# Prefetch order of the first product-form FFN weights, their split routes, and the pacing of the form builder

A Trainium2 kernel in Tile, reviewed for correctness before it was run.

## The reference

~~~python
import jax, jax.numpy as jnp
from jax import lax
import numpy as np
D_MODEL = 1024
BATCH = 1
SEQ = 512
DEPTH = 2
GRID_W = 64
ROPE_THETA = 10000.0
EPS = 1e-6
Q_BLOCK = 128
MLA_HEADS = 8
MLA_Q_LORA = 256
MLA_KV_LORA = 128
MLA_NOPE = 64
MLA_ROPE = 32
MLA_V = 64
MLA_QK = MLA_NOPE + MLA_ROPE
GQA_HEADS = 8
GQA_KV_HEADS = 2
GQA_HEAD_DIM = 64
POOL_WINDOWS = (2, 4, 8, 16)
POOL_GROUPS = 4
POOL_GROUP = 128
POOL_WIDTH = POOL_GROUPS * POOL_GROUP
N_BRANCH = 3
MLA_OUT = MLA_HEADS * MLA_V
GQA_OUT = GQA_HEADS * GQA_HEAD_DIM
D_FF = 2816
CONV_W = 3
IN_SIZES = (MLA_Q_LORA, MLA_KV_LORA, MLA_ROPE,
            GQA_HEADS * GQA_HEAD_DIM, GQA_KV_HEADS * GQA_HEAD_DIM, GQA_KV_HEADS * GQA_HEAD_DIM,
            POOL_WIDTH, N_BRANCH * D_MODEL)
IN_WIDTH = (MLA_Q_LORA + MLA_KV_LORA + MLA_ROPE
            + (GQA_HEADS + 2 * GQA_KV_HEADS) * GQA_HEAD_DIM
            + POOL_WIDTH + N_BRANCH * D_MODEL)
kernel_name = 'hybrid_mla_gqa_pool_convffn_encoder'
def rms_norm(x, g):
    xf = x.astype(jnp.float32)
    y = xf * lax.rsqrt(jnp.mean(xf * xf, axis=-1, keepdims=True) + EPS)
    return (y * g.astype(jnp.float32)).astype(x.dtype)
def split_columns(y, sizes):
    out, start = [], 0
    for n in sizes:
        out.append(y[..., start:start + n])
        start += n
    return out
def axial_rope_tables(seq_len, rot_dim):
    rows = seq_len // GRID_W
    row_idx = jnp.repeat(jnp.arange(rows, dtype=jnp.float32), GRID_W)
    col_idx = jnp.tile(jnp.arange(GRID_W, dtype=jnp.float32), rows)
    n_axis = rot_dim // 4
    inv_freq = ROPE_THETA ** (-jnp.arange(n_axis, dtype=jnp.float32) / n_axis)
    ang = jnp.concatenate([row_idx[:, None] * inv_freq, col_idx[:, None] * inv_freq], axis=-1)
    return jnp.cos(ang), jnp.sin(ang)
def apply_rope(x, cos, sin):
    half = x.shape[-1] // 2
    x1, x2 = x[..., :half], x[..., half:]
    c = cos[None, :, None, :].astype(x.dtype)
    s = sin[None, :, None, :].astype(x.dtype)
    return jnp.concatenate([x1 * c - x2 * s, x1 * s + x2 * c], axis=-1)
def block_attention(q, k, v):
    b, s, h, dk = q.shape
    g = k.shape[2]
    rep = h // g
    dv = v.shape[-1]
    scale = dk ** -0.5
    nb = s // Q_BLOCK
    qb = q.reshape(b, nb, Q_BLOCK, g, rep, dk).transpose(1, 0, 2, 3, 4, 5)
    def one_block(qi):
        sc = jnp.einsum('bqgrd,bkgd->bgrqk', qi, k, preferred_element_type=jnp.float32) * scale
        p = jax.nn.softmax(sc, axis=-1).astype(v.dtype)
        return jnp.einsum('bgrqk,bkgv->bqgrv', p, v)
    out = lax.map(one_block, qb)
    return out.transpose(1, 0, 2, 3, 4, 5).reshape(b, s, h, dv)
def mla_branch(c_q, c_kv, k_rope_raw, q_norm_g, w_uq, kv_norm_g, w_ukv, qh_g, kh_g, cos, sin):
    b, s, _ = c_q.shape
    q = (rms_norm(c_q, q_norm_g) @ w_uq).reshape(b, s, MLA_HEADS, MLA_QK)
    kv = (rms_norm(c_kv, kv_norm_g) @ w_ukv).reshape(b, s, MLA_HEADS, MLA_NOPE + MLA_V)
    k_nope, v = kv[..., :MLA_NOPE], kv[..., MLA_NOPE:]
    k_rope = jnp.broadcast_to(k_rope_raw[:, :, None, :], (b, s, MLA_HEADS, MLA_ROPE))
    k = jnp.concatenate([k_nope, k_rope], axis=-1)
    q = rms_norm(q, qh_g)
    k = rms_norm(k, kh_g)
    q = jnp.concatenate([q[..., :MLA_NOPE], apply_rope(q[..., MLA_NOPE:], cos, sin)], axis=-1)
    k = jnp.concatenate([k[..., :MLA_NOPE], apply_rope(k[..., MLA_NOPE:], cos, sin)], axis=-1)
    o = block_attention(q, k, v)
    return o.reshape(b, s, MLA_OUT)
def gqa_branch(q_raw, k_raw, v_raw, qn_g, kn_g, cos, sin):
    b, s, _ = q_raw.shape
    q = q_raw.reshape(b, s, GQA_HEADS, GQA_HEAD_DIM)
    k = k_raw.reshape(b, s, GQA_KV_HEADS, GQA_HEAD_DIM)
    v = v_raw.reshape(b, s, GQA_KV_HEADS, GQA_HEAD_DIM)
    q = apply_rope(rms_norm(q, qn_g), cos, sin)
    k = apply_rope(rms_norm(k, kn_g), cos, sin)
    o = block_attention(q, k, v)
    return o.reshape(b, s, GQA_OUT)
def pool_branch(p, w_pool, pool_scale):
    b, s, _ = p.shape
    pg = p.reshape(b, s, POOL_GROUPS, POOL_GROUP)
    pf = pg.astype(jnp.float32)
    csum = jnp.concatenate([jnp.zeros((b, 1, POOL_GROUPS, POOL_GROUP), jnp.float32),
                            jnp.cumsum(pf, axis=1)], axis=1)
    t = jnp.arange(s)
    means = []
    for gi, w in enumerate(POOL_WINDOWS):
        lo = jnp.clip(t - w // 2, 0, s)
        hi = jnp.clip(t + w - w // 2, 0, s)
        cg = csum[:, :, gi]
        total = jnp.take(cg, hi, axis=1) - jnp.take(cg, lo, axis=1)
        means.append(total / (hi - lo).astype(jnp.float32)[None, :, None])
    pooled = jnp.stack(means, axis=2)
    mixed = (pooled - pf).astype(p.dtype)
    y = jnp.einsum('bsgc,gcd->bsgd', mixed, w_pool).reshape(b, s, POOL_WIDTH)
    return y * pool_scale
def depthwise_conv(u, w, bias):
    c = u.shape[-1]
    y = lax.conv_general_dilated(u, w[:, None, :], window_strides=(1,),
                                 padding=[(CONV_W // 2, CONV_W // 2)],
                                 dimension_numbers=('NWC', 'WIO', 'NWC'),
                                 feature_group_count=c)
    return y + bias
def setup_inputs(seed: int = 0) -> dict:
    key = jax.random.key(seed)
    ks = jax.random.split(key, 24)
    f32 = jnp.float32
    def dense(k, shape, fan_in):
        return jax.random.normal(k, shape, f32) * (fan_in ** -0.5)
    def gain(k, shape):
        return 1.0 + 0.1 * jax.random.normal(k, shape, f32)
    L = DEPTH
    conv_center = jnp.zeros((CONV_W, 1), f32).at[CONV_W // 2].set(1.0)
    return {
        'x': jax.random.normal(ks[0], (BATCH, SEQ, D_MODEL), f32),
        'attn_norm_g': gain(ks[1], (L, D_MODEL)),
        'w_in': dense(ks[2], (L, D_MODEL, IN_WIDTH), D_MODEL),
        'mla_q_norm_g': gain(ks[3], (L, MLA_Q_LORA)),
        'mla_w_uq': dense(ks[4], (L, MLA_Q_LORA, MLA_HEADS * MLA_QK), MLA_Q_LORA),
        'mla_kv_norm_g': gain(ks[5], (L, MLA_KV_LORA)),
        'mla_w_ukv': dense(ks[6], (L, MLA_KV_LORA, MLA_HEADS * (MLA_NOPE + MLA_V)), MLA_KV_LORA),
        'mla_q_head_g': gain(ks[7], (L, MLA_QK)),
        'mla_k_head_g': gain(ks[8], (L, MLA_QK)),
        'gqa_q_head_g': gain(ks[9], (L, GQA_HEAD_DIM)),
        'gqa_k_head_g': gain(ks[10], (L, GQA_HEAD_DIM)),
        'pool_w': dense(ks[11], (L, POOL_GROUPS, POOL_GROUP, POOL_GROUP), POOL_GROUP),
        'pool_scale': gain(ks[12], (L, POOL_WIDTH)),
        'w_branch_mla': dense(ks[13], (L, MLA_OUT, D_MODEL), MLA_OUT),
        'w_branch_gqa': dense(ks[14], (L, GQA_OUT, D_MODEL), GQA_OUT),
        'w_branch_pool': dense(ks[15], (L, POOL_WIDTH, D_MODEL), POOL_WIDTH),
        'w_out': dense(ks[16], (L, D_MODEL, D_MODEL), D_MODEL),
        'ffn_norm_g': gain(ks[17], (L, D_MODEL)),
        'ffn_w_up': dense(ks[18], (L, D_MODEL, 2 * D_FF), D_MODEL),
        'ffn_conv_w': conv_center[None] + 0.3 * jax.random.normal(ks[19], (L, CONV_W, 2 * D_FF), f32),
        'ffn_conv_b': 0.01 * jax.random.normal(ks[20], (L, 2 * D_FF), f32),
        'ffn_w_down': dense(ks[21], (L, D_FF, D_MODEL), D_FF),
    }
def reference(x, attn_norm_g, w_in, mla_q_norm_g, mla_w_uq, mla_kv_norm_g, mla_w_ukv,
              mla_q_head_g, mla_k_head_g, gqa_q_head_g, gqa_k_head_g, pool_w, pool_scale,
              w_branch_mla, w_branch_gqa, w_branch_pool, w_out, ffn_norm_g, ffn_w_up,
              ffn_conv_w, ffn_conv_b, ffn_w_down):
    b, s, d = x.shape
    cos_m, sin_m = axial_rope_tables(s, MLA_ROPE)
    cos_g, sin_g = axial_rope_tables(s, GQA_HEAD_DIM)
    for l in range(DEPTH):
        h = rms_norm(x, attn_norm_g[l])
        proj = h @ w_in[l]
        c_q, c_kv, k_rope, gq, gk, gv, pool_in, gate_logits = split_columns(proj, IN_SIZES)
        o_mla = mla_branch(c_q, c_kv, k_rope, mla_q_norm_g[l], mla_w_uq[l], mla_kv_norm_g[l],
                           mla_w_ukv[l], mla_q_head_g[l], mla_k_head_g[l], cos_m, sin_m)
        o_gqa = gqa_branch(gq, gk, gv, gqa_q_head_g[l], gqa_k_head_g[l], cos_g, sin_g)
        o_pool = pool_branch(pool_in, pool_w[l], pool_scale[l])
        gates = jax.nn.sigmoid(gate_logits.astype(jnp.float32)).astype(x.dtype).reshape(b, s, N_BRANCH, d)
        merged = (gates[:, :, 0] * (o_mla @ w_branch_mla[l])
                  + gates[:, :, 1] * (o_gqa @ w_branch_gqa[l])
                  + gates[:, :, 2] * (o_pool @ w_branch_pool[l]))
        x = x + merged @ w_out[l]
        hf = rms_norm(x, ffn_norm_g[l])
        u = depthwise_conv(hf @ ffn_w_up[l], ffn_conv_w[l], ffn_conv_b[l])
        u_gate, u_val = u[..., :D_FF], u[..., D_FF:]
        x = x + (jax.nn.silu(u_gate) * u_val) @ ffn_w_down[l]
    return x
_drawn_inputs = setup_inputs
def setup_inputs(seed=0):
    import zlib
    import numpy as np
    out = dict(_drawn_inputs(seed))
    spreads = {}
    factors = {'mla_q_norm_g': 7.654,
     'mla_kv_norm_g': 4.207,
     'mla_q_head_g': 6.963,
     'mla_k_head_g': 6.554,
     'gqa_q_head_g': 8.0,
     'gqa_k_head_g': 8.0,
     'ffn_conv_b': 5.543}
    for name, (base, spread) in spreads.items():
        noise = np.random.default_rng([zlib.crc32(name.encode()), seed]).standard_normal(out[name].shape)
        drawn = base * np.exp(spread * noise) if base else spread * noise
        out[name] = __import__('jax').numpy.asarray(drawn.astype(out[name].dtype))
    for name, factor in factors.items():
        out[name] = (out[name] * factor).astype(out[name].dtype)
    return out
~~~

## The kernel before

This version passed the check below.

Parts that the change does not touch are left out, as marked.

~~~python
import heapq
from contextlib import ExitStack
import numpy as np
import concourse.bass as bass
import concourse.tile as tile
from concourse import mybir
from concourse._compat import with_exitstack
F32 = mybir.dt.float32
F32R = mybir.dt.float32r
I32 = mybir.dt.int32
AF = mybir.ActivationFunctionType
ALU = mybir.AluOpType
AX = mybir.AxisListType
PSUM = bass.MemoryType.PSUM
P = 128
T = 512
D = 1024
KC = D // P
L = 2
EPS = 1e-6
GRID_W = 64
D_FF = 2816
FC = D_FF // P
WINDOWS = (2, 4, 8, 16)
SLOT = 512
NSLOT = 47
WIDE = 528
NWIDE = 5
RAW = 3
ALONE = 8
EXTRA = (("q", 2, (2, 5)), ("n", 2, (6, 7)), ("v", 1, (1, 3)))
SOONER = {1: 3 * KC, 0: 6 * KC}
LAG = {2: 1, 1: 4, 0: 8}
PRO = 0.47
MID = 5
PRE_A = 16
PRE_B = 8
LA, LAP, LAF = 3, 4, 6
SIZES = (6, 5, 4, 4, 3)
PLACE = {1: 0, 2: 5, 3: 0}
KEEP = 2
PACE_H, PACE_F = 1.9, 1.0
FORMS = ("11", "12", "1", "22", "2", "4", "3")
SPOTS = ("22", "2", "4", "3")
END = object()
RSQRT_BITS = 1597463007.0
SLACK = 35
PLAN = {"gqa": (-4.2, -1.0, -0.2, 0.0, 0.65, 2.411, 4.57, 32.003),
        "mla": (-6.2, -2.9, -1.0, 0.1, 0.64, 1.678, 1.82, 35.5)}
D_ROW, D_OUT, D_IN, D_LAT = 3.4, 3.2, 4.0, 6.0
D_SUM = 2.0
D_ISSUE, D_ADD = 0.9, 4.5
REST = 0.4
W_BIAS = 2.54
C_BIAS = 0.2
PRM_AG, PRM_FG, PRM_PS, PRM_CQ, PRM_CKV = 0, 8, 16, 20, 22
PRM_W0 = 23
PRM_W1 = PRM_W0 + 2 * FC
PRM_W2 = PRM_W1 + 2 * FC
PRM_B = PRM_W2 + 2 * FC
PRM_MQ = PRM_B + 2 * FC
NPRM = PRM_MQ + 2
C_ID, C_CG, C_SG, C_CM, C_SM, C_EDGE, C_GRP, C_SEL = 0, 128, 384, 640, 768, 896, 960, 1088
NCST = C_SEL + 16
def _order(br):
    r, lag = [], LAG[br]
    for m in range(KC + lag):
        r += [(k, pos.index(m)) for k, b, pos in EXTRA if b == br and m in pos]
        if m < KC:
            r.append(("g", m))
        if m >= lag:
            r.append(("b", m - lag))
    return r
WIDTHS = {"g": [T, T], "b": [T], "q": [384, 384], "n": [256], "v": [256]}
UNITS = {"g": KC, "b": 4, "q": 4, "n": 2, "v": 2}
def _widths():
    r = [384] * KC + [T] * 8 + [T] * KC + [288] * MID + [T] + [288] * (KC - MID)
    for br in (2, 1, 0):
        late = []
        for k, _ in _order(br):
            if k in "nv":
                late = WIDTHS[k]
            else:
                r += WIDTHS[k][:1] + late + WIDTHS[k][1:]
                late = []
    return r + [T] * (2 * KC)
def _groups():
    e = np.cumsum(SIZES)
    return [(int(b - n), int(b)) for n, b in zip(SIZES, e)]
def _ffn():
    toks, late = [], []
    for g, (c0, c1) in enumerate(_groups()):
        dealt = len(late) - (KEEP * SIZES[g - 1] if g == len(SIZES) - 1 else 0)
        for n, c in enumerate(range(c0, c1)):
            if g == 0:
                toks += [("u", c, 0), ("u", c, 1)]
                continue
            now = late[:dealt * (n + 1) // (c1 - c0) - dealt * n // (c1 - c0)]
            late = late[len(now):]
            for f in FORMS:
                toks.append(("f", c, f))
                if f in SPOTS:
                    k = SPOTS.index(f)
                    toks += now[len(now) * k // len(SPOTS):len(now) * (k + 1) // len(SPOTS)]
        late += [("d", g, m, i) for m in range(KC) for i in range(c1 - c0)]
    return toks + late
def _layer_units():
    r = [("p", wd) for wd in _widths()]
    for tok in _ffn():
        if tok[0] == "u":
            r += [("u", T)] * 2
        elif tok[0] == "f":
            r.append(tok)
        elif (tok[2] * SIZES[tok[1]] + tok[3]) % 4 == 0:
            r.append(("u" if tok[1] < len(SIZES) - 1 else "p", T))
    return r
def _stream():
    pieces, slots, units, alone = [], [], [], []
    for kind, *u in _layer_units() * L:
        if kind == "f":
            if u[1] == FORMS[0]:
                first = len(pieces)
                for _ in range(4):
                    pieces.append((len(slots), 0, T))
                    slots.append(T)
                    alone.append(True)
            units.append((u[1], first))
            continue
        if len(slots) <= KC or alone[-1] or slots[-1] + u[0] > 1024:
            slots.append(0)
            alone.append(False)
        pieces.append((len(slots) - 1, slots[-1], u[0]))
        slots[-1] += u[0]
        units.append((kind, len(pieces) - 1))
    return pieces, slots, units, alone
class Filler:
    def __init__(self, gen, total):
        self.gen, self.total, self.done = gen, total, 0
    def step(self):
        if self.done < self.total:
            next(self.gen)
            self.done += 1
            return True
        return False
    def upto(self, target):
        while self.done < min(self.total, round(target)):
            self.step()
    def finish(self):
        self.upto(self.total)
        for _ in self.gen:
            raise AssertionError("more units than said")
class Clock:
    SEM = 0.15
    def __init__(self):
        self.now, self.n, self.heap, self.busy = 0.0, 0, [], False
        self.fin, self.free, self.ready = 0.0, {}, {}
        self.source = self.last = None
    def at(self, dt, fn):
        heapq.heappush(self.heap, (self.now + dt, self.n, fn))
        self.n += 1
    def took(self, engine, cost):
        start = self.now + (0.0 if self.source is None else 0.13 if self.source == engine else self.SEM)
        self.free[engine] = max(start, self.free.get(engine, 0.0)) + cost
        self.last = engine
        self.fin = max(self.fin, self.free[engine])
    def pop(self):
        t, _, fn = heapq.heappop(self.heap)
        keep, self.now = self.now, t
        busy, self.busy = self.busy, True
        self.fin = t
        fn()
        self.busy = busy
        self.now = keep
    def to(self, t):
        if self.busy:
            return
        while self.heap and self.heap[0][0] <= max(t, self.now):
            self.pop()
        self.now = max(t, self.now)
    def done(self, *key):
        self.ready[key] = self.fin + self.SEM
    def need(self, *keys):
        for k in keys:
            while k not in self.ready:
                self.pop()
            self.to(self.ready[k])
    def has(self, *keys):
        return all(self.ready.get(k, 1e9) <= self.now for k in keys)
    def chain(self, *steps, after=0.2, pace=0.0):
        def go(n, source=None):
            if n == len(steps):
                return
            keys, fn = steps[n] if isinstance(steps[n], tuple) else ((), steps[n])
            late = [self.ready.get(k, self.now + 0.5) for k in keys]
            if late and max(late) > self.now:
                self.at(max(late) - self.now, lambda: go(n))
                return
# ... lines 198 to 202 left out
    def drain(self):
        while self.heap:
            self.pop()
class Engine:
    TABLE = {AF.Exp: 2, AF.Tanh: 2, AF.Silu: 3}
    def __init__(self, ck, eng, kind):
        self.ck, self.eng, self.kind, self.table = ck, eng, kind, 0
    def _count(self, ap, per, fixed):
        n = 1
        for d in ap.shape[1:]:
            n *= d
        self.ck.took(self.kind, fixed + per * n)
    def activation(self, out, in_, func, **k):
        t = self.TABLE.get(func)
        if t and t != self.table and not (t == 2 and func is AF.Tanh and self.table == 3):
            self.table = t
            self.ck.took(self.kind, 1.28)
        self._count(out, 0.00084, 0.09 + 0.09 * (len(k) > 0))
        return self.eng.activation(out, in_, func, **k)
    def _two(self, out, *a):
        self._count(out, *((0.14, 0.1) if ALU.pow in a else (0.002145, 0.127) if self.kind == "Pool" else (0.00105, 0.07)))
    def tensor_tensor(self, out, *a):
        self._two(out, *a)
# ... lines 226 to 232 left out
    def tensor_scalar(self, out, *a):
        self._count(out, *((0.0043, 0.2) if self.kind == "Pool" else (0.00055, 0.07)))
        return self.eng.tensor_scalar(out, *a)
    def tensor_copy(self, out, in_, psum=False):
# ... lines 237 to 248 left out
def trunk(ctx: ExitStack, tc: tile.TileContext, x, w, prm, gb, cst, out):
# ... lines 250 to 253 left out
    V, A, G = Engine(ck, nc.vector, "DVE"), Engine(ck, nc.scalar, "ACT"), Engine(ck, nc.gpsimd, "Pool")
    PE, SY = nc.tensor, nc.sync
    cp = ctx.enter_context(tc.tile_pool(name="cp", bufs=1))
    rawp = ctx.enter_context(tc.tile_pool(name="rawp", bufs=RAW))
    hlp = ctx.enter_context(tc.tile_pool(name="hlp", bufs=LA + 3))
    sp = ctx.enter_context(tc.tile_pool(name="sp", bufs=NSLOT))
    wp = ctx.enter_context(tc.tile_pool(name="wp", bufs=NWIDE))
    sm = ctx.enter_context(tc.tile_pool(name="sm", bufs=2))
    pp = ctx.enter_context(tc.tile_pool(name="pp", bufs=1, space=PSUM))
    dp = ctx.enter_context(tc.tile_pool(name="dp", bufs=1, space=bass.MemoryType.DRAM))
    uid = [0]
    def slot(name, dt=F32):
        uid[0] += 1
        t = sp.tile([P, SLOT], dt, tag="s", name=f"{name}_{uid[0]}")
        return t
    def wide(name):
        uid[0] += 1
        return wp.tile([P, WIDE], F32, tag="w", name=f"{name}_{uid[0]}")
    def small(name, shape, dt=F32, bufs=2):
        uid[0] += 1
        t = sm.tile(shape, dt, tag=name, name=f"{name}_{uid[0]}", bufs=bufs)
        return t
    nbank = {"acc": 2, "S": 1, "ST": 2, "AV": 2, "mi": 1}
    banks = {k: [0.0] * n for k, n in nbank.items()}
    def ps(tag):
        while not banks[tag]:
            ck.pop()
        ck.to(heapq.heappop(banks[tag]))
        uid[0] += 1
        t = pp.tile([P, T], F32, tag=tag, name=f"ps_{tag}_{uid[0]}", bufs=nbank[tag])
        return t
    def soonest(*tags):
        for t in tags:
            while not banks[t]:
                ck.pop()
        return min(tags, key=lambda t: banks[t][0])
    def free(tag):
        heapq.heappush(banks[tag], ck.fin + ck.SEM)
    def f(ap):
        return ap.bitcast(F32)
    pieces, swidth, units, alone = _stream()
    soff = np.concatenate([[0], np.cumsum(swidth)]) * P
    st = {"dma": 0, "split": 0, "use": 0, "ffn": False}
    raws, halves, second = {}, {}, {}
    kinds = [2 if i < KC else int(a) for i, a in enumerate(alone)]
    held, room = [0, 0, 0], [RAW, 4, KC]
    def w_dma():
        i = st["dma"]
        t = rawp.tile([P, 1024], F32, tag="raw", name=f"raw{i}") if kinds[i] == 0 else slot("raw")
        SY.dma_start(t[:, :swidth[i]], w[int(soff[i]):int(soff[i + 1])].rearrange("(p c) -> p c", p=P))
        raws[i] = t
        held[kinds[i]] += 1
        st["dma"] += 1
    def w_until(i):
        while st["dma"] <= min(i, len(swidth) - 1):
            w_dma()
    def w_free(i):
        def go():
            held[kinds[i]] -= 1
            if i < KC:
                w_until(i + RAW)
            else:
                while st["dma"] < len(swidth) and held[kinds[st["dma"]]] < room[kinds[st["dma"]]]:
                    w_dma()
        at(ck.fin - ck.now, go)
    def pair(j, own=False):
        if own:
            return slot("fh", F32R), slot("fl", F32R)
        return (hlp.tile([P, T], F32R, tag="wh", name=f"wh{j}"), hlp.tile([P, T], F32R, tag="wl", name=f"wl{j}"))
    def by_transfer(hi, lo, r):
        A.activation(hi, r, AF.Copy)
        A.activation(lo, f(hi), AF.Copy, scale=-1.0)
        ck.free["Pool"] = max(ck.free.get("Pool", 0.0), ck.fin + ck.SEM)
        ck.took("Pool", D_ISSUE)
        nc.gpsimd.dma_start(f(lo), r, accum_op=ALU.add)
        ck.fin += D_ADD
    def w_split():
        j = st["split"]
        kind, pi = units[j]
        st["split"] += 1
        if kind not in "pu":
            w_form(j, kind, pi)
            return
        sl, off, wd = pieces[pi]
        w_until(sl)
        r = raws[sl][:, off:off + wd]
        hi, lo = halves[j] = pair(j)
        ck.fin = ck.now
        if kind == "u":
            by_transfer(hi[:, :wd], lo[:, :wd], r)
        else:
            if j == 0:
                V.tensor_copy(hi[:, :wd], r)
            else:
                A.activation(hi[:, :wd], r, AF.Copy)
            e = V if j < KC + 3 else pick(W_BIAS, ck.fin + ck.SEM)
            ck.free[e.kind] = max(ck.free.get(e.kind, 0.0), ck.fin + ck.SEM)
            e.tensor_tensor(lo[:, :wd], r, f(hi[:, :wd]), ALU.subtract)
        done("w", j)
        if pi + 1 == len(pieces) or pieces[pi + 1][0] > sl:
            w_free(sl)
    def w_form(j, form, pi):
        sl = [pieces[pi + n][0] for n in range(4)]
        room[1] = ALONE if any(u[0] not in "pu" for u in units[j + 1:j + 24]) else 4
        w_until(sl[3])
        a11, a12, a21, a22 = (raws[i][:, :T] for i in sl)
        ck.fin = ck.now
        if form in ("11", "12", "22"):
            hi, lo = halves[j] = pair(j, True)
            by_transfer(hi[:, :T], lo[:, :T], {"11": a11, "12": a12, "22": a22}[form])
            done("w", j)
            return
        hi, lo = halves[j] = pair(j)
        if form == "2":
            second[pi] = slot("s2")[:, :T]
        s2 = second.get(pi)
        dst, x, y, op, keys, gone = {
            "1": (a21, a21, a22, ALU.add, [], None),
            "2": (s2, a21, a11, ALU.subtract, [("sum", pi, "1")], 0),
            "4": (a12, a12, s2, ALU.subtract, [("sum", pi, "2")], None),
            "3": (s2, a22, s2, ALU.subtract, [("sum", pi, "4"), ("form", pi, "2")], 3)}[form]
        def total():
            V.tensor_tensor(dst, x, y, op)
            done("sum", pi, form)
            if gone is not None:
                w_free(sl[gone])
        def low():
            V.tensor_tensor(lo[:, :T], dst, f(hi[:, :T]), ALU.subtract)
            done("w", j)
            done("form", pi, form)
            if form == "4":
                w_free(sl[1])
            if form == "2":
                w_free(sl[2])
        chain((keys, total), lambda: A.activation(hi[:, :T], dst, AF.Copy), low, after=0.0)
    def pick(bias, t=0.0):
        t = max(t, ck.now)
        dve, pool = (max(t, ck.free.get(e, 0.0)) for e in ("DVE", "Pool"))
        return V if dve + 0.61 + bias < pool + 1.18 else G
    def w_ahead(j):
        while st["split"] <= min(j, len(units) - 1):
            w_split()
    def wnext():
        j = st["use"]
        kinds_ = [units[min(j + i, len(units) - 1)][0] for i in (0, LAP, LAF)]
        n = LAF if any(k not in "pu" for k in kinds_) else LAP if "u" in kinds_[:2] else LA
        w_ahead(j + n if j > LA else j)
        st["use"] += 1
        need(("w", j))
        return halves.pop(j)
    def mm(o, lhsT, rhs, start, stop, again=False):
        PE.matmul(o, lhsT=lhsT, rhs=rhs, start=start, stop=stop, skip_group_check=again)
# ... lines 406 to 414 left out
    XM = cp.tile([P, KC, T], F32, tag="XM", name="XM")
    HH = cp.tile([P, KC, T], F32R, tag="HH", name="HH")
    HL = cp.tile([P, KC, T], F32R, tag="HL", name="HL")
    unit = cp.tile([P, P], F32R, tag="unit", name="unit")
    C = cp.tile([P, NCST], F32, tag="C", name="C")
    xsp = dp.tile([KC, P, T], F32, tag="xsp", name="xsp")
    ident = C[:, C_ID:C_ID + P]
    mhalf = cp.tile([P, 1], F32, tag="mhalf", name="mhalf")
    keep = cp.tile([P, 1], F32, tag="keep", name="keep")
    mp = ctx.enter_context(tc.tile_pool(name="mp", bufs=4))
    prms = []
    for l in range(L):
        t = cp.tile([P, NPRM], F32, tag=f"prm{l}", name=f"prm{l}")
        prms.append(t)
    def split(hi, lo, src, scale=None, eng=None):
        steps = []
        if scale is None:
            steps.append(lambda: A.activation(hi, src, AF.Copy))
            steps.append(lambda: (eng or V).tensor_tensor(lo, src, f(hi), ALU.subtract))
        else:
            steps.append(lambda: A.activation(hi, src, AF.Copy, scale=scale))
            steps.append(lambda: V.scalar_tensor_tensor(lo, src, scale, f(hi), ALU.mult, ALU.subtract))
        return steps
    def norm_steps(gen, kc, g, sq):
        xk = XM[:, kc, :]
        hh, hl = HH[:, kc, :], HL[:, kc, :]
        t = sq if kc == 0 or sq is None else slot("sqt")
        def hi():
            A.activation(hh, xk, AF.Copy, scale=g)
            if sq is not None:
                A.activation(t[:, :T], xk, AF.Square)
        def lo():
# ... lines 447 to 472 left out
    def norm_finish(gen, out, force=False):
        if gen not in parts or not (force or ck.ready.get(("prt", gen), 1e9) + D_SUM <= ck.now):
            return
        need(("prt", gen))
        s2 = ps("S")
        mm(s2[:, :16], C[:, C_GRP:C_GRP + P], parts.pop(gen), True, True)
        a, a4 = small("fac", [P, 16]), small("fac4", [P, 16])
        rt, rbc = out["rt"], out["rbc"] = small("rt", [P, 4]), slot("rbc")
# ... lines 481 to 490 left out
        chain(mean, lambda: G.tensor_tensor(a, a, bc(mhalf, [P, 16]), ALU.pow), tokens, rows, after=0.3)
    def copy(out, in_, psum=True, bias=C_BIAS):
        n = 1
        for d in out.shape[1:]:
# ... lines 495 to 504 left out
    def rope_steps(dst, src, cs, sn, shape, half, eng2, eng=None):
        hold = []
        def parts():
            t2 = slot("rp2")
            n = 1
            for s in shape[1:]:
                n *= s
            lead = {3: "p (a b) -> p a b", 4: "p (c a b) -> p c a b"}[len(shape)]
            t2v = t2[:, :n].rearrange(lead, **dict(zip("ba" if len(shape) == 4 else "b", (shape[-1], shape[-2]))))
            hold.append(t2v)
            one, two = (Ellipsis, slice(0, half)), (Ellipsis, slice(half, 2 * half))
            eng2.tensor_tensor(t2v[one], src[two], sn[one], ALU.mult)
            eng2.tensor_tensor(t2v[two], src[one], sn[two], ALU.mult)
            if dst is not src:
                eng2.tensor_tensor(dst, src, cs, ALU.mult)
        def add():
            if dst is src:
                V.tensor_tensor(dst, src, cs, ALU.mult)
            (eng or eng2).tensor_tensor(dst, dst, hold[0], ALU.add)
        return [parts, add]
    def layer(l, sq, xsrc):
# ... lines 526 to 529 left out
        MQ, MK = [[mp.tile([P, 4, 4, 96], F32, tag="m", name=f"{n}{l}{g}") for g in range(2)] for n in ("MQ", "MK")]
# ... lines 531 to 555 left out
        def tok_major(banks, wd, between=None):
            for kc in range(KC):
                if between and kc == MID:
                    between()
                wh, wl = wnext()
                need(("H", G1, kc))
                if st["use"] == 1:
                    for n, (x_, w_) in enumerate(((HH, wh), (HL, wh), (HH, wl))):
                        for b in range(4):
                            mm(banks[b][:, :wd], x_[:, kc, b * P:b * P + P], w_[:, :wd], n == 0, False)
                    continue
                for b in range(4):
                    bs = slice(b * P, b * P + P)
# ... lines 569 to 649 left out
        for g in range(4):
            acc = ps(ptags[g])
            for n, _ in enumerate(feat_major(acc, G1)):
                norm_finish(G1, nrm, g == 1 and n == 7)
            chain(*pool_steps(g, acc, ptags[g]))
        lat = [(slot("cth", F32R), slot("ctl", F32R)) for _ in range(3)]
        def lat_turn():
            d = dp.tile([4, P, 384], F32, tag=f"dl{l}", name=f"dl{l}")
# ... lines 658 to 679 left out
        VG, KAB = [], []
# ... lines 681 to 724 left out
        def pool_product():
            wh, wl = wnext()
            for g, tag in enumerate(qtags):
                need(("mix", l, g))
                acc = ps(tag)
                ws = slice(g * P, g * P + P)
                mm3(acc, wh[:, ws], wl[:, ws], mixed[g][0][:, :T], mixed[g][1][:, :T], True, True)
                oh, ol = slot("oph", F32R), slot("opl", F32R)
                opool[g] = (oh, ol)
# ... lines 734 to 790 left out
        def gates(br, okey, odst, mode):
            hold = {}
            def gate(m):
                tag = "AV" if br == 2 and m < 2 else "acc"
                acc = ps(tag)
                yield from feat_major(acc, G1)
# ... lines 797 to 801 left out
            def branch(m):
                acc = ps("acc")
                wh, wl = wnext()
                for kc in range(4):
# ... lines 806 to 810 left out
                    mm3(acc, wh[:, ws], wl[:, ws], oh[:, :T], ol[:, :T], kc == 0, kc == 3)
                t = hold.pop(m)
                def product():
                    dst = XM[:, m, :] if mode == "first" else t[:, :T]
# ... lines 815 to 830 left out
            for k, m in _order(br):
                if k in mla_make:
                    extra, tick, when = mla_make[k](m), 0, k
                    continue
                work = branch(m) if k == "b" else gate(m)
                more, first = True, tick
                while more:
                    n = tick - first
                    if extra and (tick % 2 == 0 if when == "q" else k == "g" and n in ((2, 6) if when == "n" else (3,))):
                        if next(extra, END) is END:
                            extra = None
                        yield
                    tick += 1
                    more = next(work, END) is not END
                    yield
        mla_make = {}
        VM = {}
# ... lines 848 to 920 left out
        def two_blocks(acc, lh, ll, wh, wl, p):
            for b in (2 * p, 2 * p + 1):
                bs, os = slice(b * P, b * P + P), slice((b % 2) * 256, (b % 2) * 256 + 256)
                mm3(acc[:, os], lh[:, bs], ll[:, bs], wh[:, :256], wl[:, :256], True, True)
        def n_out(g, p, acc):
            j = slot("mns")
# ... lines 927 to 979 left out
        def block_turn(what, h, srcs, n):
            tr, to = slot("tr"), slot("tf")
            turned[what, h] = to
            d = dp.tile([P, P * n], F32, tag=f"d{what}{l}{h}", name=f"d{what}{l}{h}")
# ... lines 984 to 997 left out
        def mla_turn(what, h):
            m = (MQ if what == "tq" else MK)[h // 4]
            chain(([("mq" if what == "tq" else "mk", l, h // 4)], lambda: None),
                  *block_turn(what, h, [(0, 4, m[:, :, h % 4, :])], 3), after=0.0)
        def attention(kind, fill, okey, odst):
            gqa = kind == "gqa"
            hs, ot = {}, []
            kd = P if gqa else 96
            def key(*k):
                return (kind, l) + k
            def t_q(h):
                if gqa:
                    return t_pair(h) if h % 2 == 0 else None
                s = hs.setdefault(h, {})
                need(("tq", l, h))
                qf = turned.pop(("tq", h))
                qa, qb = s["qa"], s["qb"] = slot("qa", F32R), slot("qb", F32R)
                def lo():
# ... lines 1016 to 1019 left out
            def t_pair(h):
                if h:
                    need(("tp", l, h))
                    tp = turned.pop(("tp", h))[:, :T]
                else:
                    tp = ps("mi")
# ... lines 1026 to 1030 left out
                for i in range(2):
# ... lines 1032 to 1037 left out
                    def lo(i=i, qa=qa, qb=qb, own=own, other=other):
                        (G if h else V).tensor_tensor(qa[other, :T], tp[own], f(qa[own, :T]), ALU.subtract)
                        if i == 1 and h == 0:
                            free("mi")
                        A.activation(qb[0:64, :T], qa[own, :T], AF.Copy)
# ... lines 1043 to 1045 left out
            def go_turn(h):
                if not gqa:
                    mla_turn("tq", h)
                    mla_turn("tk", h)
# ... lines 1050 to 1053 left out
            def t_k(h):
# ... lines 1055 to 1057 left out
                need(("tk", l, h))
                kf = turned.pop(("tk", h))
                ka, kb = s["ka"], s["kb"] = slot("kh", F32R), slot("kl", F32R)
                def hi():
# ... lines 1062 to 1068 left out
            def s_max(h, b):
                s = hs[h]
                need(key("q", h))
                if not gqa:
                    need(key("kh", h))
                if b == 0:
                    s["nm"] = small("nm", [P, 4], F32R)
                sc = ps("S")
                mm(sc, s["qa"][0:kd, b:T:4], s["ka"][0:kd, :T], True, True)
                def red():
                    V.tensor_reduce(s["nm"][:, b:b + 1], sc, AX.X, ALU.max, negate=True)
                    free("S")
                def row():
# ... lines 1082 to 1085 left out
            def probs(h, k):
                s = hs[h]
                need(key("m", h), key("q", h))
                if not gqa:
                    need(key("kl", h))
                tag = soonest("ST", "mi")
                sc = ps(tag)
                kb_ = slice(k * P, k * P + P)
                if gqa:
                    mm(sc, s["ka"][:, kb_], s["qa"][:, :T], True, False)
                    mm(sc, s["kb"][0:65, kb_], s["qb"][0:65, :T], False, True)
                else:
                    mm(sc, s["kb"][0:96, kb_], s["qa"][0:96, :T], True, False)
                    mm(sc, s["ka"][0:96, kb_], s["qb"][0:96, :T], False, False)
                    mm(sc, s["ka"][0:97, kb_], s["qa"][0:97, :T], False, True)
                ph, pl = slot("ph", F32R), slot("pl", F32R)
                s["p", k] = (ph, pl)
# ... lines 1103 to 1136 left out
            def av_lo(h, k):
                s = hs[h]
                need(key("pl", h, k))
                mm(s["av"], vals(h, k)[0], s.pop(("p", k))[1][:, :T], False, False)
            def av_rest(h):
                s = hs[h]
                need(key("t", h))
                mm(s["av"], unit, s["t"][:, :T], False, True)
                o_out(h)
            def o_out(h):
                s = hs.pop(h)
                if h % 2 == 0:
                    ot[:] = [slot("oraw"), slot("osum")]
                raw, sums = ot
                js = slice(64 * (h % 2), 64 * (h % 2) + 64)
                def in_order(o, src):
                    if not gqa or h > 1:
                        o = o.rearrange("p (b i t) -> p i b t", b=4, i=4)
                        src = src.rearrange("p (i b t) -> p i b t", b=4, i=4)
# ... lines 1156 to 1182 left out
            plan = []
            tt, tq, tk, s0, ds, ah, al, end = PLAN[kind]
            for h in range(8):
                p0 = 4.0 * (h - 1)
# ... lines 1187 to 1196 left out
            def waits(fn, h, k=None):
                if fn is go_turn:
                    return [], None
                if fn is t_q:
                    if gqa and h == 0:
                        return [("gqn", l, b) for b in range(4)], "mi"
                    return [] if gqa and h % 2 else [("tp" if gqa else "tq", l, h)], None
                if fn is t_k:
                    return [("tk", l, h)] * (not gqa), None
                if fn is s_max:
                    return [key("q", h)] + [key("kh", h)] * (not gqa), "S"
                if fn is probs:
                    return [key("m", h), key("q", h)] + [key("kl", h)] * (not gqa), ("ST", "mi")
                if fn is av_hi:
                    return [key("ph", h, k)], "AV" if k == 0 else None
                return [key("t", h)] if fn is av_rest else [key("pl", h, k)], None
            def waiting(fn, *args):
                keys, tag = waits(fn, *args)
                tags = (tag,) if isinstance(tag, str) else tag or ()
                return not ck.has(*keys) or bool(tags) and not any(banks[t] and banks[t][0] <= ck.now for t in tags)
            f0, first = fill.done, plan[0][0]
            for pos, fn, args in plan:
                target = f0 + (fill.total - f0) * min(1.0, (stretch(pos) - stretch(first)) / (end - stretch(first)))
                fill.upto(target)
                while fill.done < target + SLACK and waiting(fn, *args) and fill.step():
                    pass
                fn(*args)
            fill.finish()
        ogqa, omla = {}, {}
        def units(br):
            return sum(UNITS[k] for k, _ in _order(br))
        rest = {br: Filler(gates(br, *a), units(br)) for br, a in ((1, ("og", ogqa, "add")), (0, ("om", omla, "last")))}
        def beside(now, br):
            yield from now
# ... lines 1231 to 1233 left out
        def left(fill):
            while fill.step():
                yield
            fill.finish()
        fa = Filler(beside(gates(2, "op", opool, "first"), 1), units(2) + SOONER[1])
        fa.upto(PRE_A)
        while not ck.has(("gkn", l)) and fa.step():
            pass
        gk_turn()
        chain(rotary, lambda: V.tensor_reduce(kss, kj_, AX.X, ALU.add),
              *rope_steps(krr, krt, tabm[:, 256:384].rearrange("p (b f) -> p b f", b=4),
                          tabm[:, 384:512].rearrange("p (b f) -> p b f", b=4), [P, 4, 32], 16, G),
              lambda: done("krr", l), after=20.0)
        while not ck.has(*[("gqn", l, b) for b in range(4)]) and fa.step():
            pass
        attention("gqa", fa, "og", ogqa)
        mla_turn("tq", 0)
        mla_turn("tk", 0)
        fb = Filler(beside(left(rest[1]), 0), units(1) - SOONER[1] + SOONER[0])
        fb.upto(PRE_B)
        while not ck.has(("tq", l, 0)) and fb.step():
            pass
        attention("mla", fb, "om", omla)
# ... lines 1257 to 1274 left out
        fin = {}
        st["ffn"] = True
        groups = _groups()
        norm_begin(G2, sq)
        forms = {}
        def build_forms():
            for q in range(4):
                m = mp.tile([P, 3, T], F32R, tag="m", name=f"tf{l}{q}")
# ... lines 1283 to 1318 left out
            chain(*[z for q in range(4) for z in (lambda q=q: normed(2 * q), lambda q=q: normed(2 * q + 1), lambda q=q: sums(q))],
                  after=0.0, pace=PACE_H)
            chain(*[z for name in FORMS if name != "4" for q in range(4) for z in cut(name, q)], after=0.3, pace=PACE_F)
        chain(([("rbc", G2)], build_forms), after=3.0)
        def keep_act(c):
            g = next(i for i, (c0, c1) in enumerate(groups) if c0 <= c < c1)
            i = c - groups[g][0]
            if g in PLACE and PLACE[g] + i < KC:
                return HH[:, PLACE[g] + i, :], HL[:, PLACE[g] + i, :]
            if g < len(groups) - 1:
                return slot("ah", F32R)[:, :T], slot("al", F32R)[:, :T]
            uid[0] += 1
            return wp.tile([P, WIDE], F32R, tag="w", name=f"ah_{uid[0]}")[:, :T], slot("al", F32R)[:, :T]
        def convolve(c, part, u):
# ... lines 1333 to 1348 left out
            def prod():
                V.tensor_tensor(a[:, :T], a[:, :T], gated.pop(c)[:, :T], ALU.mult)
            return steps + [([("gate", l, c)], prod), *split(ah, al, a[:, :T], eng=G if c < SIZES[0] - 1 else V), lambda: done("act", l, c)]
        def plain(c, part):
            n = 2 * c + part
            tag = tags[n % 3]
            acc = ps(tag)
            for i, _ in enumerate(feat_major(acc, G2)):
                norm_finish(G2, fin, n == 2 and i == 6)
            u = slot("u")
            def scale():
# ... lines 1360 to 1363 left out
        def product(c, name):
# ... lines 1365 to 1379 left out
            for q in range(4):
                need(("tf", l, name, q))
                ws, d = slice(q * P, q * P + P), forms[name, q]
                mm3(o, wh[:, ws], wl[:, ws], d[:, 0:256], d[:, 256:512], q == 0 and name in ("11", "12", "1", "22"),
                    q == 3, name not in ("12", "22"))
            u, v, (sa, sb) = quad["u"], quad["v"], quad["s"]
            lo, hi = slice(0, 256), slice(256, 512)
# ... lines 1387 to 1424 left out
        def down(g, m, i):
            c0, c1 = groups[g]
            n, kc, ends = c1 - c0, c0 + i, g == len(groups) - 1
            b = m * n + i
            if b % 4 == 0:
# ... lines 1430 to 1432 left out
            need(("act", l, kc))
            if ends and last and m == KC - 1:
                if i == 0:
                    state["tail"] = []
# ... lines 1437 to 1460 left out
            steps = [resid]
            if ends and not last:
                if m == 0:
                    state["sq"] = slot("sq")
                steps += norm_steps(G2 + 1, m, prms[l + 1][:, PRM_AG + m:PRM_AG + m + 1], state["sq"])
            chain(*steps)
        for kind, *tok in _ffn():
            {"u": plain, "f": product, "d": down}[kind](*tok)
        sq = state.get("sq")
        st["ffn"] = False
# ... lines 1471 to 1485 left out
    for _ in range(8):
        PE.matmul(idle, lhsT=ones, rhs=ones[:, None, :].to_broadcast([P, 4, P]), start=True, stop=True)
    free("mi")
    for kc in range(KC):
# ... lines 1490 to 1512 left out
    ck.drain()
    assert st["use"] == len(units), st
def _blocks(wm, kcs):
    n = wm.shape[1]
# ... lines 1517 to 1519 left out
def _pack_weights(i):
    res = []
    for l in range(L):
# ... lines 1523 to 1531 left out
        res += rows(gk, gv, kr)
        res.insert(len(res) - KC + MID, i["pool_w"][l].transpose(1, 0, 2).reshape(P, T))
        uq, ukv = i["mla_w_uq"][l], i["mla_w_ukv"][l].reshape(P, 8, P)
        wb = (i["w_branch_mla"][l], i["w_branch_gqa"][l], i["w_branch_pool"][l])
# ... lines 1536 to 1552 left out
        up, dn = i["ffn_w_up"][l], i["ffn_w_down"][l]
        for kind, *tok in _ffn():
            if kind == "u":
                c, part = tok
# ... lines 1557 to 1591 left out
def _tables(rot):
# ... lines 1593 to 1597 left out
    c, s = np.cos(ang), np.sin(ang)
    def tok(a):
        return a.astype(np.float32).reshape(4, P, rot).transpose(1, 0, 2).reshape(P, 4 * rot)
    return tok(np.concatenate([c, c], axis=1)), tok(np.concatenate([-s, s], axis=1))
# ... lines 1602 to 1615 left out
def kernel(**inputs):
# ... lines 1617 to 1628 left out
    aps = {n: nc.dram_tensor(n, a.shape, mybir.dt.from_np(a.dtype), kind="ExternalInput").ap()
           for n, a in arrays.items()}
    aps["out"] = nc.dram_tensor("out", (KC, P, T), F32, kind="ExternalOutput").ap()
# ... lines 1632 to 1637 left out
~~~

## The change

The change spreads the weight loads for the first two product-form FFN chunks across the plain FFN chunks, so eight standalone 512-wide loads arrive before the products begin. `_layer_units` emits `("q",)` markers, which `_stream` turns into early slots that the first two `"11"` forms then claim. One plain weight unit in four is split by a direct subtraction instead of an accumulating DMA, which relieves the DMA path. The activation-side forms are built at a faster pace so that they are ready when the products start.

~~~diff
--- before.py
+++ after.py
@@ -38,9 +38,9 @@
 LA, LAP, LAF = 3, 4, 6
 SIZES = (6, 5, 4, 4, 3)
 PLACE = {1: 0, 2: 5, 3: 0}
 KEEP = 2
-PACE_H, PACE_F = 1.9, 1.0
+PACE_H, PACE_F = 0.9, 0.8
 FORMS = ("11", "12", "1", "22", "2", "4", "3")
 SPOTS = ("22", "2", "4", "3")
 END = object()
 RSQRT_BITS = 1597463007.0
@@ -107,21 +107,32 @@
 def _layer_units():
     r = [("p", wd) for wd in _widths()]
     for tok in _ffn():
         if tok[0] == "u":
-            r += [("u", T)] * 2
+            r += [("u", T), ("p" if tok[2] else "u", T)] + [("q",)]
         elif tok[0] == "f":
             r.append(tok)
         elif (tok[2] * SIZES[tok[1]] + tok[3]) % 4 == 0:
             r.append(("u" if tok[1] < len(SIZES) - 1 else "p", T))
     return r
 def _stream():
     pieces, slots, units, alone = [], [], [], []
+    early, plain = [], 0
     for kind, *u in _layer_units() * L:
+        if kind == "q":
+            plain = (plain + 1) % (2 * SIZES[0])
+            if plain and plain >= 2 * SIZES[0] - 8:
+                early.append(len(slots))
+                slots.append(T)
+                alone.append(True)
+            continue
         if kind == "f":
             if u[1] == FORMS[0]:
                 first = len(pieces)
                 for _ in range(4):
+                    if early:
+                        pieces.append((early.pop(0), 0, T))
+                        continue
                     pieces.append((len(slots), 0, T))
                     slots.append(T)
                     alone.append(True)
             units.append((u[1], first))
@@ -295,9 +306,9 @@
     soff = np.concatenate([[0], np.cumsum(swidth)]) * P
     st = {"dma": 0, "split": 0, "use": 0, "ffn": False}
     raws, halves, second = {}, {}, {}
     kinds = [2 if i < KC else int(a) for i, a in enumerate(alone)]
-    held, room = [0, 0, 0], [RAW, 4, KC]
+    held, room = [0, 0, 0], (RAW, ALONE, KC)
     def w_dma():
         i = st["dma"]
         t = rawp.tile([P, 1024], F32, tag="raw", name=f"raw{i}") if kinds[i] == 0 else slot("raw")
         SY.dma_start(t[:, :swidth[i]], w[int(soff[i]):int(soff[i + 1])].rearrange("(p c) -> p c", p=P))
@@ -349,13 +360,12 @@
             e = V if j < KC + 3 else pick(W_BIAS, ck.fin + ck.SEM)
             ck.free[e.kind] = max(ck.free.get(e.kind, 0.0), ck.fin + ck.SEM)
             e.tensor_tensor(lo[:, :wd], r, f(hi[:, :wd]), ALU.subtract)
         done("w", j)
-        if pi + 1 == len(pieces) or pieces[pi + 1][0] > sl:
+        if pi + 1 == len(pieces) or pieces[pi + 1][0] != sl:
             w_free(sl)
     def w_form(j, form, pi):
         sl = [pieces[pi + n][0] for n in range(4)]
-        room[1] = ALONE if any(u[0] not in "pu" for u in units[j + 1:j + 24]) else 4
         w_until(sl[3])
         a11, a12, a21, a22 = (raws[i][:, :T] for i in sl)
         ck.fin = ck.now
         if form in ("11", "12", "22"):
~~~

## The check

The check is the build for the chip, then a run in the instruction-level simulator with its race detector on. The run must end, and the outputs must be finite and agree with the reference within bounds. The ways it can end:

A. it passes
B. a data race: two accesses to the same memory (SBUF, PSUM or DRAM) that nothing orders, a PSUM bank conflict among them
C. a semaphore race: a wait that different increments can meet, or an increment or clear that is not ordered with a wait and can change what the wait sees
D. deadlock or hang: instructions wait on each other for ever, whether the build finds the cycle, the simulator stops, or the run times out
E. NaN or inf turns up in an output or on the way
F. wrong values: finite, but they differ from the reference by more than the check allows
G. a read of memory that was never written or still holds another tile's data, or an access out of bounds
H. the build refuses the kernel: no space, an operand or instruction that the hardware rules do not allow, or a check of the builder such as low-precision accumulation
I. the chip stops the program with an error

## The review, before the run

**Stream bookkeeping.** A `("q",)` marker takes `continue` before any piece or unit is appended, so `wnext` still sees one unit per use. `plain` runs modulo 12 and each layer has 12 plain tokens. Values 4 to 11 each add one early slot, eight per layer. Chunks 6 and 7 pop four each, so `early` is empty before chunk 8 and again before layer 1. All seven forms of a chunk keep the same `first`, and `sl` in `w_form` looks up each slot separately. Non-consecutive slots are therefore safe there.

**Host layout.** Part of `_pack_weights` is hidden. If it places arrays by the `(slot, offset, width)` of each piece, the new order is followed automatically. If it grouped consecutive pieces, the values would be wrong. Pieces carry explicit offsets, so placement by piece is the natural reading.

**Releasing raw slots: least trusted.** The test is now `pieces[pi + 1][0] != sl`. The last plain unit needs this, because its successor is an early slot with a lower index.

The test misfires once per layer. Chunk 6 receives 9 of the 48 group-0 down tokens, which makes units at b=0, 4 and 8. The first two fill slot X and b=8 half-fills slot Y. Chunk 7's pieces come from `early` and append no slot, so b=12 lands in Y at offset 512.

After b=8 the next piece is an early slot, so `w_free(Y)` runs. After b=12 it runs again. `held[0]` ends one too low per layer, so four raw tiles can be outstanding against `RAW` = 3, and five late in layer 1.

What this does:
- `raws[Y]` is kept and the second half is still read as a tracked access. Y's buffer cannot be reused before that read, so no bytes are overwritten.
- At the first misfire the outstanding tiles are Y, the slot of b=16, and the next down slot. The raw slot after that lies behind chunk 9's four standalone slots. `room[1]` holds those until chunk 7's are freed, which is about when b=12 has been split.
- Later, an extra load waits for the oldest raw tile. That tile's readers need only its own finished DMA and the `wh`/`wl` buffers; they do not depend on the waiting load. The result is a stall, not a cycle.

**The 47-slot pool.** Standalone raws share tag `"s"` with activations, temporaries and own-pair halves, and first writes keep code order. Early tiles stay live until chunks 6 and 7 use them. The old version already let `room[1]` reach 8 from the first `w_form`, six units ahead of use. Both versions therefore have eight raws beside the 12 group-0 activation slots in the product phase. The new overlap is earlier in the plain phase, when fewer activations are live. Faster pacing allocates any form slots sooner, but also retires temporaries sooner. Hidden lines in `build_forms` prevent an exact count, so a slot deadlock is the main remaining risk.

**Standalone counts.** Form `"2"` frees slots 0 and 2, `"4"` frees 1 and `"3"` frees 3, once each. `held[1]` returns to zero.

**Alignment.** Packing the layer-0 widths leaves the last slot full at 1024 before the FFN. Each plain token then fills one slot. In layer 1, early7 forces a fresh slot for the last token even if packing starts misaligned.

**Split routes and numerics.** The `"p"` route writes the same high part and `r - hi`, as other units already do. A lookahead of 3 instead of 4 at some units only delays splitting. Nothing new reads PSUM from GpSimd.

**Ordering and space.** Pace values move emission only; products still call `need(("tf", l, name, q))`. No pool or tile grows, and no manual semaphore or PSUM bank changes. `room` as a tuple is safe because its only visible assignment is removed.

Chances: A 70%, B 2%, C 1%, D 14%, E 1%, F 6%, G 2%, H 3%, I 1%.

Forecast: A.

## The result

The version deadlocked.

~~~text
DeadlockException: Deadlock detected!
Tile raw172_8650 (needed by I-8651, InstDMACopy from kernel.py::314) is waiting for a slot of tag 'raw' of pool 'rawp' (bufs=3); all of that tag's slots are held by raw169_8478, raw170_8502, raw171_8600.
If the tiles on a line above must be live at the same time, raise bufs= for their tag or give some of them another tag.
  line 1642, in kernel: with tile.TileContext(nc) as tc:
~~~

## The repair

A later version passed the same check. Against the failing version:

~~~diff
--- before.py
+++ after.py
@@ -110,42 +110,43 @@
         if tok[0] == "u":
             r += [("u", T), ("p" if tok[2] else "u", T)] + [("q",)]
         elif tok[0] == "f":
             r.append(tok)
         elif (tok[2] * SIZES[tok[1]] + tok[3]) % 4 == 0:
             r.append(("u" if tok[1] < len(SIZES) - 1 else "p", T))
     return r
 def _stream():
     pieces, slots, units, alone = [], [], [], []
-    early, plain = [], 0
+    early, plain, fresh = [], 0, False
     for kind, *u in _layer_units() * L:
         if kind == "q":
             plain = (plain + 1) % (2 * SIZES[0])
             if plain and plain >= 2 * SIZES[0] - 8:
                 early.append(len(slots))
                 slots.append(T)
                 alone.append(True)
             continue
         if kind == "f":
             if u[1] == FORMS[0]:
-                first = len(pieces)
+                first, fresh = len(pieces), True
                 for _ in range(4):
                     if early:
                         pieces.append((early.pop(0), 0, T))
                         continue
                     pieces.append((len(slots), 0, T))
                     slots.append(T)
                     alone.append(True)
             units.append((u[1], first))
             continue
-        if len(slots) <= KC or alone[-1] or slots[-1] + u[0] > 1024:
+        if len(slots) <= KC or fresh or alone[-1] or slots[-1] + u[0] > 1024:
             slots.append(0)
             alone.append(False)
+        fresh = False
         pieces.append((len(slots) - 1, slots[-1], u[0]))
         slots[-1] += u[0]
         units.append((kind, len(pieces) - 1))
     return pieces, slots, units, alone
 class Filler:
     def __init__(self, gen, total):
         self.gen, self.total, self.done = gen, total, 0
     def step(self):
         if self.done < self.total:
@@ -1322,19 +1323,19 @@
                 def low():
                     V.tensor_tensor(dl, src(), f(dh), ALU.subtract)
                     done("tf", l, name, q)
                     if name == "12":
                         done("tf", l, "4", q)
                 key = ("tt", l, q) if n == "tt" else ("hn", l, 2 * q + (name == "12"))
                 return [([key], lambda: A.activation(dh, src(), AF.Copy)), low]
             chain(*[z for q in range(4) for z in (lambda q=q: normed(2 * q), lambda q=q: normed(2 * q + 1), lambda q=q: sums(q))],
                   after=0.0, pace=PACE_H)
-            chain(*[z for name in FORMS if name != "4" for q in range(4) for z in cut(name, q)], after=0.3, pace=PACE_F)
+            chain(*[z for name in ("11", "12", "1", "2", "22", "3") for q in range(4) for z in cut(name, q)], after=0.3, pace=PACE_F)
         chain(([("rbc", G2)], build_forms), after=3.0)
         def keep_act(c):
             g = next(i for i, (c0, c1) in enumerate(groups) if c0 <= c < c1)
             i = c - groups[g][0]
             if g in PLACE and PLACE[g] + i < KC:
                 return HH[:, PLACE[g] + i, :], HL[:, PLACE[g] + i, :]
             if g < len(groups) - 1:
                 return slot("ah", F32R)[:, :T], slot("al", F32R)[:, :T]
             uid[0] += 1
~~~

## Which parts matter

Each of these was run through the same check:

- the repair without its part at lines 119 to 119 (from `early, plain = [], 0`) of the failing version: passed the check
- the repair without its part at lines 1331 to 1331 (from `chain(*[z for name in FORMS if name != "4" for q in range(4) for z in `) of the failing version: passed the check
- only the part of the repair at lines 119 to 119 (from `early, plain = [], 0`) of the failing version: deadlocked, as before
- only the part of the repair at lines 130 to 130 (from `first = len(pieces)`) of the failing version: deadlocked, as before
- only the part of the repair at lines 140 to 143 (from `if len(slots) <= KC or alone[-1] or slots[-1] + u[0] > 1024:`) of the failing version: deadlocked, as before
- only the part of the repair at lines 1331 to 1331 (from `chain(*[z for name in FORMS if name != "4" for q in range(4) for z in `) of the failing version: deadlocked, as before

## Why

**The fault.** `_stream` fills a weight slot in two pieces that are not neighbours in `pieces`, and the new release test frees that slot twice.

Layer 0 enters the FFN with 68 slots, the last of them full. The plain tokens and their eight early slots take 68 to 87. In chunk 6 the down units at b=0 and b=4 fill slot 88, and b=8 half-fills slot 89. Chunk 7's `"11"` form takes its four pieces from `early`, so no slot is appended. The unit at b=12 therefore meets `if len(slots) <= KC or alone[-1] or slots[-1] + u[0] > 1024:` with every term false and lands in the second half of slot 89.

After b=8 the next piece is an early slot, so `if pi + 1 == len(pieces) or pieces[pi + 1][0] != sl:` is true and `w_free` runs. After b=12 it runs again. `held[0]` is now one below the number of raw tiles really outstanding, and nothing ever corrects it.

From there `held[kinds[st["dma"]]] < room[kinds[st["dma"]]]` admits a fourth load against `bufs=RAW`, which is 3.

**The named tiles.** Counting on, layer 0 ends at slot 167. Layer 1's eight 384-wide units go two to a slot, into 168 to 171, and its first 512-wide unit opens slot 172. Freeing 168 leaves 169, 170 and 171 outstanding, but the counter reads 2, so the load of 172 is issued. These are the tool's three holders and its waiter.

In code order the holders' loads come first, then I-8651. With `LA` = 3, kc=1, which ends slot 168, is split at layer 0's last `wnext` but one. The split of kc=3, the last reader of 169, is written only at layer 1's first `wnext`. So the load of 172 waits for a release that depends on a reader written after it. A correct counter would have held it until `w_free(169)`, which follows that reader.

**The repair.** Setting `fresh` at each `"11"` form and testing it when packing put b=12 in a new slot together with b=16. Slot 89 is freed once, and the later slot numbers do not change. This cures the miscount and does not merely hide it; the pool keeps its three buffers.

The runs agree. Setting the flag alone and testing it alone both deadlock, since each is inert without the other. The initial value is not needed: the first pass short-circuits on `len(slots) <= KC` and then assigns `fresh = False`. The reordered form list has nothing to do with it: the repair passes without it, and on its own it deadlocks. The two working parts without the other two were not run.

The pace constants, the larger `room`, the early slots, the `"p"` route and the `!=` test all remain in the passing version, so even together they do not deadlock once the packing is mended. None of them was run alone.

**Not settled.** A load placed before a reader is not yet a cycle: raw171 was issued in the same way, one ahead, and got its slot. Something that kc=2's or kc=3's split waits for must in turn wait behind I-8651. The end of layer 0 and the start of layer 1 lie between the load and kc=3's split. A transfer there that is queued behind the load and that the split depends on could close the cycle, but the tool prints only the slot wait, so that link is a guess.

## On a chip

No program for the chip came out: the build stopped when `tile.TileContext` closed, so this is a real failure to schedule and not only a checker's objection. This rests on the tool message; what the chip would do with such an order is not shown.

## The review in hindsight

The review found the cause and chose another letter. It traced b=8 and b=12 into one slot, saw `w_free` run twice, and stated that "four raw tiles can be outstanding against `RAW` = 3".

It then dismissed this: "That tile's readers need only its own finished DMA and the `wh`/`wl` buffers; they do not depend on the waiting load. Other ready loads may pass it. The result is a stall, not a cycle." Other ready loads cannot pass the waiting load: the whole kernel is inside `tc.manual_schedule()`, so the loads keep their written order on `nc.sync`. The review assumed there that nothing a reader waits for sits behind the blocked load. It counted slots only around the first misfire, chunks 7 to 9, where standalone slots thin out the raw loads, and not for the later loads it mentions.

The review's own count, one too low per layer and five tiles late in layer 1, implies that the counter never recovers. Counting slots on to the layer boundary shows raw slots 163 to 172 in an unbroken run, and the `LA` = 3 lookahead points to the load of 172 being issued in layer 0's tail, when the model clock reaches the end of kc=1's split, while the last reader of 169 is written in layer 1. By that point the guarantee that a load follows the last reader of the buffer it takes is gone, and an argument over all work in between was needed to rule out a cycle.

Its forecast for D went mainly to the 47-slot pool, which the message does not name.

## What to carry to other kernels

When a kernel keeps its own count of tiles in flight to match a pool's `bufs`, check that every tile is released exactly once. A test that frees a tile whenever the next piece lies in a different tile frees it once per run of its pieces, so recheck it whenever the order of pieces changes. A count that ends one too low stays wrong: follow it past the place of the slip to the longest unbroken run of that tag and to the layer boundaries. A load written before the last reader of the buffer it needs should be treated as a possible deadlock, even if earlier loads in the same position got through.
